# A change to a kernel

A Trainium2 kernel in Tile. Each change is traced through the code before it is run; then its result is given, and at the end why.

## The inputs

From the reference program:

~~~python
D_MODEL = 1024
BATCH = 1
SEQ = 256
DEPTH = 2
GRID_W = 64
CTX_LEN = 256
A_HEADS = 8
A_KV_HEADS = 2
A_HEAD_DIM = 64
A_WINDOW = 128
A_BLOCK = 128
ROPE_BASE = 10000.0
B_HEADS = 4
B_DK = 128
B_DV = 128
C_HEADS = 4
C_DK = 96
C_DV = 192
C_GATE_RANK = 16
C_GATE_TAU = 16.0
D_GROUPS = 4
D_GROUP_DIM = 64
CHUNK = 64
N_EXPERTS = 16
N_GROUPS = 4
E_PER_GROUP = N_EXPERTS // N_GROUPS
TOP_K = 2
D_FF = 512
N_EVEN = (DEPTH + 1) // 2
N_ODD = DEPTH // 2
A_Q = A_HEADS * A_HEAD_DIM
A_KV = A_KV_HEADS * A_HEAD_DIM
B_KW = B_HEADS * B_DK
B_VW = B_HEADS * B_DV
C_KW = C_HEADS * C_DK
C_VW = C_HEADS * C_DV
D_W = D_GROUPS * D_GROUP_DIM
IN_EVEN = A_Q + 2 * A_KV + 3 * B_KW + 2 * B_VW
MIX_EVEN = A_Q + B_VW
IN_ODD = 2 * C_KW + 2 * C_VW + 2 * C_GATE_RANK + D_W
MIX_ODD = C_VW + D_W
DEEPNORM_ALPHA = (2 * DEPTH) ** 0.25
DEEPNORM_BETA = (8 * DEPTH) ** -0.25
LN_EPS = 1e-5
NEG = -1e30
kernel_name = "hybrid_dit_swa_hgrn2_gla_fnet_moe"
_drawn_inputs = setup_inputs
def setup_inputs(seed: int = 0) -> dict:
    key = jax.random.key(seed)
    ks = jax.random.split(key, 24)
    f32 = jnp.float32
    D = D_MODEL
    def nrm(k, shape, scale):
        return jax.random.normal(k, shape, f32) * scale
    return {
        'x': nrm(ks[0], (BATCH, SEQ, D), 1.0),
        'c': nrm(ks[1], (BATCH, D), 1.0),
        'ctx': nrm(ks[2], (BATCH, CTX_LEN, D), 1.0),
        'c_ctx': nrm(ks[3], (D,), 1.0),
        'w_ada': nrm(ks[4], (DEPTH, D, 6 * D), 0.5 * D ** -0.5),
        'b_ada': nrm(ks[5], (DEPTH, 6 * D), 0.02),
        'ln_g': 1.0 + nrm(ks[6], (DEPTH, 2, D), 0.02),
        'ln_b': nrm(ks[7], (DEPTH, 2, D), 0.02),
        'w_in_even': nrm(ks[8], (N_EVEN, D, IN_EVEN), D ** -0.5),
        'attn_sink': nrm(ks[9], (N_EVEN, A_HEADS), 0.5),
        'hgrn_lb_logits': nrm(ks[10], (2, N_EVEN + 1, B_KW), 0.5),
        'hgrn_norm': 1.0 + nrm(ks[11], (N_EVEN, B_VW), 0.02),
        'w_out_even': nrm(ks[12], (N_EVEN, MIX_EVEN, D), DEEPNORM_BETA * MIX_EVEN ** -0.5),
        'w_in_odd': nrm(ks[13], (N_ODD, D, IN_ODD), D ** -0.5),
        'gla_gate_w': nrm(ks[14], (N_ODD, 2, C_GATE_RANK, C_KW), C_GATE_RANK ** -0.5),
        'gla_gate_b': nrm(ks[15], (N_ODD, 2, C_KW), 0.5),
        'gla_norm': 1.0 + nrm(ks[16], (N_ODD, C_VW), 0.02),
        'w_out_odd': nrm(ks[17], (N_ODD, MIX_ODD, D), DEEPNORM_BETA * MIX_ODD ** -0.5),
        'w_router': nrm(ks[18], (D, N_EXPERTS), D ** -0.5),
        'b_router': nrm(ks[19], (N_EXPERTS,), 0.01),
        'w_expert_gate': nrm(ks[20], (DEPTH, N_EXPERTS, D, D_FF), D ** -0.5),
        'w_expert_up': nrm(ks[21], (DEPTH, N_EXPERTS, D, D_FF), D ** -0.5),
        'w_expert_down': nrm(ks[22], (DEPTH, N_EXPERTS, D_FF, D), DEEPNORM_BETA * D_FF ** -0.5),
    }
def setup_inputs(seed=0):
    import zlib
    import numpy as np
    out = dict(_drawn_inputs(seed))
    spreads = {}
    factors = {'ctx': 3.476,
     'c_ctx': 2.684,
     'b_ada': 2.959,
     'attn_sink': 8.0,
     'hgrn_lb_logits': 3.048,
     'hgrn_norm': 33.391,
     'gla_gate_w': 5.016,
     'gla_gate_b': 3.971,
     'gla_norm': 45.571}
    for name, (base, spread) in spreads.items():
        noise = np.random.default_rng([zlib.crc32(name.encode()), seed]).standard_normal(out[name].shape)
        drawn = base * np.exp(spread * noise) if base else spread * noise
        out[name] = __import__('jax').numpy.asarray(drawn.astype(out[name].dtype))
    for name, factor in factors.items():
        out[name] = (out[name] * factor).astype(out[name].dtype)
    return out
~~~

## The kernel

This version passes the check below. Parts that the changes do not touch are left out, as marked.

~~~python
from contextlib import ExitStack, contextmanager
import numpy as np
import concourse.bass as bass
import concourse.tile as tile
from concourse import mybir
from concourse._compat import with_exitstack
FP = mybir.dt.float32
FR = mybir.dt.float32r
BF = mybir.dt.bfloat16
I32 = mybir.dt.int32
AF = mybir.ActivationFunctionType
OP = mybir.AluOpType
# ... lines 13 to 15 left out
D = 1024
# ... lines 17 to 20 left out
NW = 3
NX = 9
NR = 2 + NX + NW
NE_ = 4
DEPTH = 3
SEQ = [4 * (i % 4) + i // 4 for i in range(NE)]
def _consts():
# ... lines 28 to 30 left out
    def add(name, a):
# ... lines 32 to 37 left out
        parts.append(b)
# ... lines 39 to 66 left out
    same = (a // 64) == (b // 64)
# ... lines 68 to 105 left out
def hybrid_dit_kernel(ctx: ExitStack, tc: tile.TileContext, *aps, dbg=None, stop=99):
# ... lines 107 to 115 left out
    def pool(stack, name, bufs=1, side="left"):
        return stack.enter_context(tc.tile_pool(name=name, bufs=bufs, side=side, reuse_waits="tile"))
    cp = ctx.enter_context(tc.tile_pool(name="cp", bufs=1))
    wp = ctx.enter_context(tc.tile_pool(name="wp", bufs=NW))
    small = ctx.enter_context(tc.tile_pool(name="small", bufs=2))
    adap = ctx.enter_context(tc.tile_pool(name="adap", bufs=2))
    rp = ctx.enter_context(tc.tile_pool(name="rp", bufs=1, side="right", reuse_waits="tile"))
# ... lines 123 to 169 left out
    def load_w(src, k, n, pool=wp):
# ... lines 171 to 193 left out
    def norm_cols(lr):
# ... lines 195 to 198 left out
        yield
# ... lines 200 to 202 left out
        yield
    bz = cp.tile([128, 512], FP, name="bz")
    nc.gpsimd.memset(bz, 0.0)
    def ada_load(l, j, ring=None):
        src = w_ada[l][:, j * 512:(j + 1) * 512]
        ws = []
        for q in range(2):
            w = ring.tile([128, 4, 512]) if ring else wp.tile([128, 4, 512], FP, name="w", tag="w")
            nc.sync.dma_start(w, src[q * 512:(q + 1) * 512, :].rearrange("(k p) n -> p k n", p=128))
            ws.append(w)
        return ws, (l, j)
    def ada_part(ld):
        ws = ld[0]
# ... lines 216 to 222 left out
    def ada_col(l, j, ld=None):
        sb = adap.tile([128, 512], FP, name="adas", tag="adas")
        nc.scalar.copy(sb, ada_part(ld or ada_load(l, j)))
        ps = trt()
        for f in range(4):
            nc.tensor.matmul(ps[:, 2 * f:2 * f + 2], sb[:, f * 128:(f + 1) * 128], C("sel2"), start=True, stop=True,
                             skip_group_check=True)
        o = cols[:, l, SLOT[j // 2], (j % 2) * 4:(j % 2) * 4 + 4, :]
        nc.vector.tensor_tensor(o, ps[:, 0:8].rearrange("p (f r) -> p f r", r=2),
                                bcol[:, l, j, :, None].to_broadcast([128, 4, 2]), op=OP.add)
    def ada_row(l, j, dsts, add1=0.0, col=False, ld=None, bz_=None):
        ld = ld or ada_load(l, j)
# ... lines 235 to 239 left out
        yield
# ... lines 241 to 288 left out
    def ln_stats_act(a, junk):
# ... lines 290 to 293 left out
        nc.vector.tensor_scalar(mv[:, 1:2], sm[:, 0:1], -1.0 / D, None, op0=OP.mult)
        nc.vector.tensor_scalar(mv[:, 0:1], sm[:, 0:1], 1.0 / D, None, op0=OP.mult)
        nc.scalar.activation(junk, a, AF.Square, bias=mv[:, 1:2], accum_out=sm[:, 1:2])
        rstd_act(rs, sm[:, 1:2], 1.0 / D)
# ... lines 298 to 349 left out
    def affine_rows(p, l, i):
        g = p.tile([128, D], FP, name=f"lng{l}{i}")
        b = p.tile([128, D], FP, name=f"lnb{l}{i}")
# ... lines 353 to 370 left out
        ws = p.tile(shp, FP, name="rw0", bufs=1)
# ... lines 372 to 476 left out
            V.tensor_tensor(jt, ge[:, :, 0:NU], ge[:, :, 1:NU + 1], op=OP.subtract)
            V.scalar_tensor_tensor(rk, rj, -64.0, rk, op0=OP.mult, op1=OP.add)
            V.tensor_tensor(R, C("iota")[:, None, :].to_broadcast([128, 2, 64]),
                            rk[:, :, None].to_broadcast([128, 2, 64]), op=OP.is_equal)
            last = n == NB - 1
            if last:
                ci = self.p.tile([1, 2, 16], I32, name="rci")
                for q, w_ in enumerate((32, 64)):
                    V.tensor_scalar(ci[:, q], ps[0:1, 16:32], float(w_ - 1), None, op0=OP.add)
                    V.tensor_scalar(self.cni[:, q], ci[:, q], 5 + q, None, op0=OP.logical_shift_right)
                V.tensor_reduce(self.cni[:, 2, 0:1], self.cni[:, 1], axis=AX.X, op=OP.max)
            if self.l:
                gates(g)
                f = g[:, :, None]
            else:
                f = C(f"tok{NB}").rearrange("p (i b) -> p i b", i=2)[:, :, b:b + 1]
            V.tensor_tensor(jt, jt, f.to_broadcast([128, 2, NU]), op=OP.mult)
            V.tensor_tensor(Cm, OH[:, :, :, None].to_broadcast([128, 2, 16, NU]),
                            jt[:, :, None, :].to_broadcast([128, 2, 16, NU]), op=OP.mult)
            if self.l:
                for j in range(NU):
                    for o in (0, 64):
                        for i in range(2):
                            nc.tensor.matmul(self.tps[o:o + 64, j * 16:j * 16 + 16], R[:, i], Cm[:, i, :, j],
                                             start=n == 0 and i == 0 and j == 0, stop=last and i == 1,
                                             skip_group_check=True, tile_position=(0, o))
                if last:
                    V.tensor_copy(self.gt, self.tps[:, 0:16 * NU].rearrange("p (u e) -> p u e", u=NU))
                return
            for o in range(2):
                for i in range(2):
                    nc.tensor.matmul(self.tps[o * 64:o * 64 + 64, 0:8 * NU], R[:, i],
                                     Cm[:, i].rearrange("p e j -> p (e j)")[:, o::2], start=n == 0 and i == 0,
                                     stop=last and i == 1, skip_group_check=True, tile_position=(0, o * 64))
            if last:
                V.tensor_scalar(self.io[:, 1], self.tps[:, 0:8 * NU], float(NONE), None, op0=OP.add)
                V.tensor_scalar(self.io[:, 0], self.io[:, 1], NONE | (self.NT - 1), None, op0=OP.bitwise_and)
            gates(self.pw[:, :, b])
    def chunk_att(at, kt, qq, nb, d):
        ap = mmt()
        av = ap.rearrange("p (b t) -> p b t", b=4)
        msk = C("ub" if d else "uf").bitcast(u32)
        rng = []
        for i in range(4):
            ps, c0 = i * 32, (i // 2) * 64
            if (i % 2 == 0) != (d == 1):
                rng.append((ps, c0, c0 + 64))
            else:
                rng.append((ps, ps, ps + 32))
        for b in range(nb):
            for ps, lo, hi in rng:
                nc.tensor.matmul(av[ps:ps + 32, b, lo:hi], kt[:, b, ps:ps + 32], qq[:, b, 1, lo:hi], start=True,
                                 stop=True, skip_group_check=True, tile_position=(0, ps))
        for ps, lo, hi in rng:
            nc.vector.copy_predicated(at[ps:ps + 32, :, lo:hi],
                                      msk[ps:ps + 32, None, lo:hi].to_broadcast([32, nb, hi - lo]),
                                      av[ps:ps + 32, 0:nb, lo:hi])
    ORDER = ([0, 1, 2, 3, 4, 5, 6, 7], [3, 2, 1, 0, 7, 6, 5, 4])
    def mixer0(s0, sr):
        win = w_in_even[0]
        sc2 = rp.tile([128, 2, D], FP, name="sc2", tag="m", bufs=2)
        sh2 = rp.tile([128, 2, D], FP, name="sh2", tag="m", bufs=2)
        mA = pool(s0, "mA")
        g1 = mA.tile([128, 2, D], FP, name="g1")
        sx = ExitStack()
        mC = pool(sx, "mC", side="right")
        hx = mC.tile([128, 8, 512], FP, name="hx")
        qT = mC.tile([128, 4, 512], FP, name="qT")
        sm = s0.enter_context(ExitStack())
        m0 = pool(sm, "m0")
        zx = m0.tile([128, 4, D], FP, name="zx")
        z = zx.rearrange("p (d c) (e n) -> p d (c e) n", d=2, e=2)
        hqT, hi = hx[:, 0:4], hx[:, 4:8]
        gate = m0.tile([128, 4, 512], FP, name="gate")
        kT2 = [m0.tile([128, 2, 512], FR, name=f"kT{i}") for i in range(2)]
        v = m0.tile([128, 4, 128], FP, name="v")
        mk = m0.tile([128, 2, 128], BF, name="mk")
        idb = m0.tile([128, 128], BF, name="idb")
        snk = m0.tile([128, 8], FP, name="snk")
        def fill0():
# ... lines 557 to 562 stand in the diff
            xn, xT = zx, hx
            m2 = pool(sa, "m2", 2)
            sq_ = sa.enter_context(ExitStack())
            mq = pool(sq_, "mq0")
            att_c[0] = mq.tile([128, n1 - n0], FP, name="att_c")
            nc.scalar.dma_start(xn[:, 2:4, :], x[0].rearrange("(b p) n -> p b n", p=128))
            lds = [ada_load(0, j) for j in (2, 0)]
            nc.scalar.dma_start(xn[:, 0:2, :], ctxin[0].rearrange("(b p) n -> p b n", p=128))
            lds += [ada_load(0, j) for j in (3, 1)]
            for n, b in enumerate((2, 3, 0, 1)):
                normalize(xn[:, b, :], xn[:, b, :])
                xn_transpose(xT, xn[:, b, :], b)
                if n < 2:
                    ada_col(*lds[n][1], lds[n])
            modulate_split(0, xT, up, range(4))
            for ld in lds[2:]:
                ada_col(*ld[1], ld)
            wt = split_w(m2, win[:, 512:768], 8, 256)
            nc.sync.dma_start(att_c[0], cst_d[:, n0:n1])
            modulate_split(0, xT, up, range(4, 8))
            if "uT0" in dbg:
                ud = m1.tile([128, 8, 512], FP, name="ud")
                nc.vector.tensor_tensor(ud, up[0].bitcast(FP), up[1].bitcast(FP), op=OP.add)
                dump("uT0", ud)
            if stop < 1:
                return None
            row_bcast(snk, attn_sink[0:1, :])
            def feat(wt, o, dst_fn):
                ps = mmt()
                mm3(ps, lambda i, k: wt[i][:, k, o:o + 128], lambda i, k: up[i][:, k, :], 8)
                dst_fn(ps)
            def toks(wt, n, o, dst_fn, bp):
                ps = mmt()
                for i2 in range(2):
                    b = bp * 2 + i2
                    mm3(ps[:, i2 * n:(i2 + 1) * n], lambda i, k: up[i][:, k, b * 128:(b + 1) * 128],
                        lambda i, k: wt[i][:, k, o:o + n], 8)
                dst_fn(ps[:, 0:2 * n].rearrange("p (b n) -> p b n", b=2), bp)
            def rope(t):
                ps = trt()
                nc.tensor.matmul(ps[:, 0:256], C("perm"), t, start=True, stop=True)
                r = mq.tile([128, 256], FP, name="rot", tag="rot")
                nc.vector.tensor_tensor(r, ps[:, 0:256], C("sin"), op=OP.mult)
                nc.vector.tensor_tensor(t, t, C("cos"), op=OP.mult)
                nc.vector.tensor_tensor(t, t, r, op=OP.add)
            def low_bound():
                lr = mz.tile([4, 512], FP, name="lr")
                nc.scalar.dma_start(lr, lbl.rearrange("d i n -> (d i) n"))
                yield
                lt = trt()
                for q in range(4):
                    nc.tensor.transpose(lt[:, q * 4:q * 4 + 4], lr[:, q * 128:(q + 1) * 128], ident[0:4, 0:4])
                lc = mz.tile([128, 4, 2, 2], FP, name="lc")
                nc.vector.tensor_copy(lc, lt[:, 0:16].rearrange("p (q d i) -> p q d i", q=4, d=2))
                lm = mz.tile([128, 4, 2], FP, name="lm")
                nc.vector.tensor_tensor(lm, lc[:, :, :, 0], lc[:, :, :, 1], op=OP.max)
                for i in range(2):
                    nc.vector.tensor_tensor(lc[:, :, :, i], lc[:, :, :, i], lm, op=OP.subtract)
                nc.scalar.activation(lc, lc, AF.Exp)
                nc.vector.tensor_tensor(lm, lc[:, :, :, 0], lc[:, :, :, 1], op=OP.add)
                nc.vector.reciprocal(lm, lm)
                nc.vector.tensor_tensor(lm, lm, lc[:, :, :, 0], op=OP.mult)
                yield
                for d in range(2):
                    lp = mmt()
                    for q in range(4):
                        nc.tensor.matmul(lp[:, q * 128:(q + 1) * 128], lm[:, q, d:d + 1].to_broadcast([128, 128]), ident,
                                         start=True, stop=True, skip_group_check=True)
                    nc.scalar.copy(lb[:, d, :], lp)
                yield
            fl = fill0()
            kT = qT[:, 3, :]
            feat(wt, 0, lambda ps: nc.scalar.copy(kT, ps))
            rope(kT[:, 256:512])
            for kv in range(2):
                for hf in range(2):
                    nc.scalar.copy(kT2[0][hf * 64:hf * 64 + 64, kv, :], kT[kv * 64:kv * 64 + 64, :])
                for hf in range(2):
                    ks = slice(kv * 64, kv * 64 + 64)
# ... lines 642 to 703 left out
        with ExitStack() as sb:
            m2 = pool(sb, "m4", 2)
            tc.keep_in_program_order(nc.scalar.preload_act_table_set("natural_log_exp_and_others"))
            def att_scores(b, kv, rsum):
                W = 256 if b < 2 else 512
# ... lines 709 to 720 left out
                for g in range(4):
                    hh = kv * 4 + g
                    sp = mmt()
                    for i in range(2):
                        nc.tensor.matmul(sp[:, 0:W], Q[:, g, :], kT2[i][:, kv, 0:W], start=i == 0,
# ... lines 726 to 730 left out
                    nc.vector.tensor_reduce(nm[:, g:g + 1], sp[:, 0:W], axis=AX.X, op=OP.max)
                    nc.vector.tensor_scalar(nm[:, g:g + 1], nm[:, g:g + 1], snk[:, hh:hh + 1], -1.0, op0=OP.max,
                                            op1=OP.mult)
                    nc.scalar.activation(P[:, g, 0:W], sp[:, 0:W], AF.Exp, bias=nm[:, g:g + 1],
# ... lines 735 to 740 left out
            def att_values(b, Ps, ops):
                nk = 2 if b < 2 else 4
                for kb in range(nk):
                    pts = []
                    for kv in range(2):
# ... lines 746 to 749 left out
                        pts.append(m2.tile([128, 512], FP, name="pts", tag="pts", bufs=3))
# ... lines 751 to 755 left out
            def attention():
                for b in (2, 3, 0, 1):
                    rsum = m2.tile([128, 4, 2], FP, name="rsum", tag="rsum")
                    Ps = []
                    for kv in range(2):
                        Ps.append(att_scores(b, kv, rsum[:, :, kv]))
                        yield
# ... lines 763 to 774 left out
                    yield
            def hgrn(hd):
                hc = slice(hd * 128, hd * 128 + 128)
                qh, ats, Ss = [], [], []
                for d in range(2):
# ... lines 780 to 817 left out
                    yield
                    at = m2.tile([128, 4, 128], FP, name="at", tag="at")
# ... lines 820 to 835 left out
                    qh.append(qq)
                    ats.append(at)
                    Ss.append(S)
                    if d:
                        nc.vector.tensor_tensor(at, at, ats[0], op=OP.add)
                    yield
# ... lines 842 to 866 left out
                yield
            def side():
                for n in range(4):
                    next(fl, None)
                    yield
                router_prep(0, 2, m2)
                for _ in attention():
                    yield
                for _ in fl:
                    yield
# ... lines 877 to 898 left out
        for n in range(4):
            w = wp.tile([128, 8, 256], FP, name="w", tag="w")
# ... lines 901 to 909 left out
            wos.append(wo)
# ... lines 911 to 914 left out
        hx, hc = (rh.tile([128, 2, D], FP, name=n, tag=n) for n in ("hx", "hc"))
# ... lines 916 to 920 left out
        u_d = dr.tile([512, D], FP, name="u_d0")
        hT = wp.tile([128, 2, 8, 128], FP, name="w", tag="w")
        ub = wp.tile([128, 2, D], FP, name="w", tag="w")
        junk = po.tile([128, D], BF, name="junk")
# ... lines 925 to 943 left out
    def mixer1(s0, sr, h, rh, hc, y_d, pw, g2s, pre, ring):
# ... lines 945 to 954 left out
        def cols_w(o, n, ws=None):
# ... lines 956 to 965 left out
        with ExitStack() as sa:
            m1 = pool(sa, "n1")
            lnr = [m1.tile([128, D], FP, name=f"lnr{i}") for i in range(2)]
            gnb = m1.tile([128, 768], FP, name="gnb1")
            def y_load(b):
                yk = rp.tile([128, 2, D], FP, name="yk", tag="m", bufs=2)
# ... lines 972 to 975 left out
            def block(b, yk):
# ... lines 977 to 981 left out
                yield
                nc.vector.tensor_tensor(y, y, g2s[r], op=OP.mult)
                nc.vector.scalar_tensor_tensor(hb, hb, ALPHA, y, op0=OP.mult, op1=OP.add)
                yield
                scale_shift(hb, hb, lnr[0], lnr[1], ln_stats(hb))
                yield
# ... lines 988 to 991 left out
                yield
                xT = m1.tile([128, 8, 128], FP, name="xT1", tag="xT1", bufs=2)
                for q in range(2):
# ... lines 995 to 1006 left out
                    yield
                split(up[0][:, :, bs], up[1][:, :, bs], xT)
                yield
            def blocks(ba, bb, skew):
                ga, gb = block(ba, y_load(ba)), block(bb, y_load(bb))
                for _ in range(skew):
                    next(ga)
                    yield
                for _ in ga:
                    next(gb)
                    yield
                for _ in gb:
                    yield
            wt = cols_w(1568, 256, pre)
            for i in range(2):
                nc.sync.dma_start(lnr[i], (ln_g, ln_b)[i][0, 1:2, :].to_broadcast([128, D]))
# ... lines 1023 to 1048 left out
        free = hc.rearrange("p b n -> p (b n)")
# ... lines 1050 to 1060 left out
        g12 = rp.tile([128, 2, D], FP, name="g2", tag="g2")
        g2, g1 = g12[:, 0], g12[:, 1]
        IT = 1.0 / 16
        def kvr_w(i):
            o = 296 * i
            wt = cols_w(384 + o, 296)
            for b in range(4):
                toks(wt, 296, b, lambda ps, b: (nc.scalar.copy if b % 2 else nc.vector.tensor_copy)(
                    kvr[:, b, o:o + 296], ps))
                yield
        def decays():
# ... lines 1072 to 1075 left out
            for d in range(2):
                for b in (2, 3, 0, 1):
# ... lines 1078 to 1084 left out
                    yield
        def z_cols():
            wt = cols_w(2336, 256)
            for b in (2, 3):
                toks(wt, 256, b, lambda ps, b: nc.vector.tensor_copy(zz[:, b - 2, :], ps))
                yield
        def fourier():
            dft = wp.tile([128, _DFT.shape[1]], FP, name="w", tag="w")
            nc.sync.dma_start(dft, dft_d)
            for fc in range(2):
# ... lines 1095 to 1104 left out
                yield
        def gla(hd):
# ... lines 1107 to 1114 left out
            for d in range(2):
# ... lines 1116 to 1139 left out
                yield
# ... lines 1141 to 1143 left out
                yield
# ... lines 1145 to 1148 left out
                for n in range(7):
# ... lines 1150 to 1162 left out
                    if n in (3, 6):
                        yield
                qh.append(qq)
                ats.append(at)
                Ss.append(S)
# ... lines 1168 to 1186 left out
            for b in range(2):
                nc.vector.scalar_tensor_tensor(og[:, b, vc], ops[:, b * 192:(b + 1) * 192], rr[:, b:b + 1],
                                               gate[:, b, vc], op0=OP.mult, op1=OP.mult)
            yield
        def weave(*gens):
            gens = list(gens)
            while gens:
                for g in list(gens):
                    if next(g, gens) is gens:
                        gens.remove(g)
        def both(*gens):
            for g in gens:
                yield from g
        def ada_g():
            for j, t in ((4, g1), (5, g1), (10, g2), (11, g2)):
                yield from ada_row(1, j, [("rowc", t)])
                yield
        def prep():
            router_prep(1, 1, m2)
            yield
        for _ in kvr_w(3):
            pass
        weave(both(kvr_w(0), kvr_w(1)), decays())
        weave(gla(0), gla(3), both(kvr_w(2), z_cols()))
        weave(gla(1), gla(2), both(fourier(), ada_g(), prep()))
        mix = [rp.tile([128, 8, 256], FR, name=f"mix1{i}", tag="m", bufs=2) for i in range(2)]
        for k in range(6):
            tp = trt()
            for b in range(2):
                nc.tensor.transpose(tp[:, b * 128:(b + 1) * 128], og[:, b, k * 128:(k + 1) * 128], ident)
            split(mix[0][:, k, :], mix[1][:, k, :], tp[:, 0:256])
        fm_ = fm.rearrange("p (c n) -> p c n", c=2)
        split(mix[0][:, 6:8, :], mix[1][:, 6:8, :], fm_)
        if "mixT1" in dbg:
            mx = m2.tile([128, 8, 256], FP, name="mx1", bufs=1)
            nc.vector.tensor_tensor(mx, mix[0].bitcast(FP), mix[1].bitcast(FP), op=OP.add)
            dump("mixT1", mx)
        sm.close()
        wr_ = pool(sr, "wr1", side="right")
        ring.slots += [lambda sh, dt: wr_.tile(sh, dt, name="wx", tag="w", bufs=NE_)] * NE_
        ring.load_more(NE_)
        po = pool(s0, "po1")
        wos = []
        for n in range(4):
            w = load_w(w_out_odd[0][:, n * 256:(n + 1) * 256], 8, 256)
            wo = [po.tile([128, 8, 256], FR, name=f"wo1{i}", tag=f"wo{i}", bufs=4) for i in range(2)]
            split(wo[0], wo[1], w)
            wos.append(wo)
        lnr = affine_rows(po, 1, 0)
        hT = wp.tile([128, 2, 8, 128], FP, name="w", tag="w")
        rt = Router(1, 2, pool(s0, "rt1", 2))
        def first(n, b):
            bs, hb = slice(n * 128, n * 128 + 128), h[b]
            out_proj(h, b, lambda i, k: mix[i][:, k, bs], wos, g1, po)
            h_transpose(hT[:, n], hb)
            rt.logits(n, 0, hT[:, n])
            st = ln_stats(hb, True)
            scale_shift(hb, hb, *lnr, st)
            t = rt.normed(n, 0, st)
            return n, b, hb, ln_stats(hb, True), t
        uh, ul = (p.tile([128, 2, D], FR, name=f"u{i}", tag=t) for i, (p, t) in enumerate(((rh, "hc"), (wr_, "ul"))))
        def second(n, b, hb, st, t):
            rt.choose(n, n, 0, st, t)
            nb = small.tile([128, 1], FP, name="nb", tag="nb")
            nc.vector.scalar_tensor_tensor(nb, st[0], -1.0, st[1], op0=OP.mult, op1=OP.mult)
            for i in range(2):
                cs = slice(i * 512, i * 512 + 512)
                u = po.tile([128, 512], FP, name="opt", tag="opt", bufs=2)
                nc.scalar.activation(u, hb[:, cs], AF.Identity, bias=nb, scale=st[1])
                split(uh[:, n, cs], ul[:, n, cs], u)
        for a in [first(n, b) for n, b in enumerate((2, 3))]:
            second(*a)
        return g2, g1, rt, uh, ul
    class Ring:
        def __init__(self, l):
            self.l, self.slots, self.n, self.loads, self.W = l, [], 0, [], {}
            self.todo = []
            for e, before in zip(SEQ + [None], [None] + SEQ):
                self.todo += [(e, i, q) for i in range(2) for q in range(2) if e is not None]
# ... lines 1266 to 1275 stand in the diff
        def load_more(self, n, after=None):
            for e, i, q in self.todo[:n]:
                src = (w_gate, w_up, w_down)[i][self.l, e]
                k, m = (4, 512) if i < 2 else (2, 1024)
                w = self.tile([128, k, m])
                ins = nc.sync.dma_start(w, src[q * k * 128:(q + 1) * k * 128, :].rearrange("(k p) n -> p k n", p=128))
                self.loads.append(ins)
                for a in [after] + self.loads[-1 - DEPTH:-DEPTH]:
                    if a is not None:
                        tc.add_manual_dep(ins.ins, a.ins.name,
                                          mybir.DependencyInfo(mybir.DependencyClass.Sync, mybir.DependencyReason.DATA),
                                          reason="a short queue of loads")
                self.W.setdefault(e, []).append(w)
            del self.todo[:n]
    def zeros(ps, zb):
        nc.tensor.matmul(ps, zb, zb[:, None, :].to_broadcast([128, ps.shape[1] // 128, 128]), start=True, stop=True)
    def mid(hs, hp):
        nc.scalar.activation(hs, hp[0:64, :], AF.Silu)
        nc.vector.tensor_tensor(hs, hs, hp[64:128, :], op=OP.mult)
    def hpose(p, tp, hs, tag, o=0):
        r = hs.shape[0]
        for k in range(4):
            nc.tensor.transpose(tp[:, k * r:(k + 1) * r], hs[:, k * 128:(k + 1) * 128], ident[o:o + r, o:o + r])
        hT = p.tile([128, 4, r], FP, name="hT", tag=tag, bufs=1)
        nc.vector.tensor_copy(hT, tp[:, 0:4 * r].rearrange("p (k t) -> p k t", k=4))
        return hT
    def up(hp, xT, ws):
        for k in range(8):
            for i in range(2):
                nc.tensor.matmul(hp[i * 64:i * 64 + 64, :], xT(k), ws[2 * i + k // 4][:, k % 4, :],
                                 start=k == 0, stop=k == 7, skip_group_check=True, tile_position=(0, i * 64))
    def down(yp, hT, ws):
        for k in range(4):
            for n in range(2):
                nc.tensor.matmul(yp[n * 64:n * 64 + 64, :], hT[:, k, :],
                                 ws[4 + k // 2][:, k % 2, n * 512:(n + 1) * 512],
                                 start=k == 0, stop=k == 3, skip_group_check=True, tile_position=(0, n * 64))
    POOL, PE, ACT, DVE = (mybir.EngineType.Pool, mybir.EngineType.PE, mybir.EngineType.Activation,
                          mybir.EngineType.DVE)
    def moe0(s0, u_d, rt, ring):
        NT, NU, cni, io = rt.NT, rt.NU, rt.cni, rt.io
# ... lines 1317 to 1324 stand in the diff
        y_d = dr.tile([2 * NT, D], FP, name="y_d")
        xg = [xp_.tile([128, D], FP, name=f"xg{i}") for i in range(3)]
        xo_ = xp_.tile([128, D], FP, name="xo")
        xo = [xo_[0:64, :], xo_[64:128, :]]
        hs2 = [yo[64:128, i * 512:(i + 1) * 512] for i in range(2)]
        yss = [xp_.tile([128, D], FP, name=f"ys{i}") for i in range(2)]
        dc = xp_.tile([64, 2, 1], I32, name="dc")
        bzs = [xp_.tile([128, 512], FP, name=f"bz{i}") for i in range(2)]
        for i, t in enumerate(bzs):
            nc.vector.memset(t, 0.0)
            nc.scalar.dma_start(t[0:2, :], b_ada[0:1, (10 + i) * 512:(11 + i) * 512].to_broadcast([2, 512]))
        for t in xg + [xo_, yo] + yss:
# ... lines 1337 to 1343 stand in the diff
            return (trt if turn[0] % 2 else act)()
        def count(e, *engines):
            return nc.values_load(cni[0:1, 0, e:e + 1], engines=engines,
                                  skip_runtime_bounds_check_because="a count of at most NT tokens, for branches only")
        with ExitStack() as es:
            e2p = pool(es, "e4p0", 2)
            def gather(t, col):
                return nc.gpsimd.indirect_dma_start(out=t, out_offset=None, in_=u_d[:, :],
                                                    in_offset=bass.IndirectOffsetOnAxis(ap=col, axis=0),
                                                    bounds_check=NT - 1, oob_is_err=False)
            def scatter(ys, dcol):
                nc.gpsimd.indirect_dma_start(out=y_d[:, :],
                                             out_offset=bass.IndirectOffsetOnAxis(ap=dcol, axis=0),
                                             in_=ys, in_offset=None, bounds_check=2 * NT - 1, oob_is_err=False)
            def xpose(xt):
                xT = e2p.tile([128, 8, 128], FP, name="xT", tag="xT")
                for q in range(2):
                    xp = trt()
                    for k in range(4):
                        kk = q * 4 + k
                        nc.tensor.transpose(xp[:, k * 128:(k + 1) * 128], xt[:, kk * 128:(kk + 1) * 128], ident)
                    (nc.vector.tensor_copy if q else nc.scalar.copy)(xT[:, q * 4:q * 4 + 4, :],
                                                                    xp.rearrange("p (k t) -> p k t", k=4))
                return [xT[:, :, 0:64], xT[:, :, 64:128]]
            def chunks(xT):
                return lambda k: xT[:, k, :]
            def rows_out(ys, yp):
                for n in range(2):
                    ns, rs_ = slice(n * 512, n * 512 + 512), slice(n * 64, n * 64 + 64)
                    (nc.vector.tensor_copy if n else nc.scalar.copy)(ys[:, ns], yp[rs_, :])
            NP = NU // 2
            def gathers(n):
                e = SEQ[n]
                return gather(xg[n % 3], io[:, 0, e * NP:e * NP + 1])
            def gather3(n):
                e = SEQ[n]
                with tc.If(count(e, POOL) > 4):
                    gather(xo[n % 2], io[0:64, 0, e * NP + 1:e * NP + 2])
            def scatters(e, ys):
                scatter(ys, io[:, 1, e * NP:e * NP + 1])
                with tc.If(count(e, POOL) > 4):
                    scatter(yo[0:64, :], io[0:64, 1, e * NP + 1:e * NP + 2])
            def unit_up(m, ws):
                xp = act()
                xT2 = e2p.tile([128, 8, 64], FP, name="xT2", tag="xT2", bufs=1)
                for k in range(8):
                    nc.tensor.transpose(xp[:, k * 64:(k + 1) * 64], xo[m][:, k * 128:(k + 1) * 128],
                                        ident[m * 64:m * 64 + 64, m * 64:m * 64 + 64])
                nc.vector.tensor_copy(xT2, xp.rearrange("p (k t) -> p k t", k=8))
                hp2 = bank()
                up(hp2, chunks(xT2), ws)
                mid(hs2[m], hp2)
            def unit_down(m, ws):
                hT2 = hpose(e2p, bank(), hs2[m], "hT2", 64)
                yp2 = bank()
                down(yp2, hT2, ws)
                rows_out(yo[0:64, :], yp2)
            def first_up(n, xT, nu):
                ws = W[SEQ[n]]
                hp = [mmt() for _ in range(2)]
                hs = e2p.tile([128, 512], FP, name="hs", tag="hs", bufs=2)
                zeros(hp[1], zb)
                up(hp[0], chunks(xT[0]), ws)
                with tc.If(nu > 2):
                    up(hp[1], chunks(xT[1]), ws)
                    with tc.If(nu > 4):
                        unit_up(n % 2, ws)
                for j in range(2):
                    mid(hs[j * 64:j * 64 + 64, :], hp[j])
                return hs
            def then_down(n, hT, nu):
                e = SEQ[n]
                ws = W.pop(e)
                ys = yss[n % 2]
                yp = [mmt() for _ in range(2)]
                down(yp[0], hT[0], ws)
                rows_out(ys[0:64, :], yp[0])
                with tc.If(nu > 2):
                    down(yp[1], hT[1], ws)
                    rows_out(ys[64:128, :], yp[1])
                    with tc.If(nu > 4):
                        unit_down(n % 2, ws)
                scatters(e, ys)
                load_more(6)
            def large():
                with tc.If(nc.values_load(cni[0:1, 2, 0:1], min_val=1, max_val=NU) > 3):
# ... lines 1430 to 1438 stand in the diff
                                unit_up(0, ws)
                                unit_down(0, ws)
                                scatter(yo[0:64, :], dc[:, 1])
                            unit(1, slice(e * NP + 1, e * NP + 2))
                            with tc.If(nv > 4):
                                with tc.For_i(2, NP, 1) as jv:
# ... lines 1445 to 1451 stand in the diff
            for n in range(NE + 1):
                before = hs
                if n < NE:
                    if n + 2 < NE:
                        gathers(n + 2)
                    if n + 1 < NE:
                        gather3(n + 1)
                    nus[n] = count(SEQ[n], PE, ACT, DVE)
                    hs = first_up(n, xTs.pop(0), nus[n])
                if n:
                    hT = hpose(e2p, bank(), before, "hT")
                    hT = [hT[:, :, 0:64], hT[:, :, 64:128]]
                if n + 1 < NE:
                    xTs.append(xpose(xg[(n + 1) % 3]))
# ... lines 1466 to 1477 stand in the diff
            for ld in lds[2:]:
                ada_col(*ld[1], ld)
        return y_d, [g2[:, 0], g2[:, 1]], pre
    def moe1(s0, us, ul, rt, g2, ys, ring):
        NT, NU, cni, r1, gt = rt.NT, rt.NU, rt.cni, rt.r1, rt.gt
        NB = len(us)
        nx = NX + 1 - len(ring.slots)
        wx = pool(s0, "wx1")
        ring.slots += [lambda sh, dt: wx.tile(sh, dt, name="wx", tag="w", bufs=nx)] * nx
        ring.slots += [lambda sh, dt: rp.tile(sh, dt, name="wm", tag="m", bufs=2)] * 2
        ring.slots += [lambda sh, dt: wp.tile(sh, dt, name="w", tag="w")] * NW
        W, load_more = ring.W, ring.load_more
        ep = pool(s0, "e3p1")
        zb = ep.tile([128, 128], BF, name="zb")
        nc.vector.memset(zb, 0.0)
        io1 = ep.tile([128, 64], FP, name="io1")
        nc.vector.tensor_scalar(io1, C("iota"), 1.0, None, op0=OP.add)
        Y = ep.tile([128, 2, D], FR, name="Y")
        load_more(nx + 2 + NW)
        accs = [[mmt() for _ in range(2)] for _ in us]
        turn = [0]
        def bank():
            turn[0] += 1
            return (trt if turn[0] % 2 else act)()
        def select(sel, e0, step, j=0):
            r = r1[:, :, e0::step] if step else r1[:, :, e0:e0 + 1]
            shp = [128, NB, r.shape[2], 64]
            if j:
                for b in range(NB):
                    nc.vector.tensor_scalar(sel[:, b, 0], io1, float(64 * j), r1[:, b, e0:e0 + 1], op0=OP.add,
                                            op1=OP.is_equal)
            else:
                nc.vector.tensor_tensor(sel, io1[:, None, None, :].to_broadcast(shp), r[:, :, :, None].to_broadcast(shp),
                                        op=OP.is_equal)
        def columns(ps, k, sel):
            for b in range(NB):
                for i, u in enumerate((us[b], ul[b])):
                    nc.tensor.matmul(ps, u[:, k * 128:(k + 1) * 128], sel[:, b].rearrange("p e s -> p (e s)"),
                                     start=b == 0 and i == 0, stop=b == NB - 1 and i == 1, skip_group_check=True)
        with ExitStack() as es:
            e2p = pool(es, "e4p1")
            def half_group(sel, q):
                xT = e2p.tile([128, 4, 256], FP, name="xT", tag="xT", bufs=3)
                for c in range(2):
                    ps = bank()
                    for i in range(2):
                        columns(ps[:, i * 256:(i + 1) * 256], q * 4 + c * 2 + i, sel)
                    for i in range(2):
                        k = q * 4 + c * 2 + i
                        s1, s0_ = cols[:, 1, 3, k, 0:1], cols[:, 1, 2, k, 0:1]
                        o, src = xT[:, c * 2 + i, :], ps[:, i * 256:(i + 1) * 256]
                        if i:
                            nc.scalar.activation(o, src, AF.Identity, bias=s0_, scale=s1)
                        else:
                            nc.vector.tensor_scalar(o, src, s1, s0_, op0=OP.mult, op1=OP.add)
                return xT
            def seats(sel):
                ps = bank()
                wT = e2p.tile([128, 2, 256], FR, name="wT", tag="wT", bufs=2)
                for m in range(2):
                    for b in range(NB):
                        s = sel[:, b, 2 * m:2 * m + 2].rearrange("p e s -> p (e s)").bitcast(FP)
                        nc.tensor.transpose(ps[:, m * 256 + b * 128:m * 256 + (b + 1) * 128], s, ident)
                nc.vector.tensor_copy(wT, ps.rearrange("p (m t) -> p m t", m=2))
                return wT
            def group(g):
                sel = e2p.tile([128, NB, 4, 64], FR, name="sel", tag="sel")
                select(sel, g, 4)
                a = half_group(sel, 0)
                yield
                b = half_group(sel, 1)
                G[g] = a, b, seats(sel)
                yield
            def row_out(y, yp, e, j, n):
                rs_ = slice(n * 64, n * 64 + 64)
                nc.vector.scalar_tensor_tensor(y, yp[rs_, :], gt[rs_, j, e:e + 1], g2[rs_, n * 512:(n + 1) * 512],
                                               op0=OP.mult, op1=OP.mult)
            def parts(halves=(slice(0, D),)):
                for cs in halves:
                    split(Y[:, 0, cs], Y[:, 1, cs], ys[:, cs])
# ... lines 1558 to 1609 left out
            for n in range(NE + 1):
                if n < NE:
                    e = SEQ[n]
                    ws = W[e]
# ... lines 1614 to 1630 left out
                if n:
                    e = SEQ[n - 1]
                    ws = W.pop(e)
                    o = (n - 1) % 2 * 64
                    y = ys[o:o + 64, :]
# ... lines 1636 to 1649 left out
                    load_more(6)
            in_order(start, (PE, ACT, DVE))
            with tc.If(nc.values_load(cni[0:1, 2, 0:1], min_val=1, max_val=NU) > 2):
                for e in range(NE):
                    nv = nc.values_load(cni[0:1, 1, e:e + 1], min_val=0, max_val=NU)
                    with tc.If(nv > 2):
                        ring.todo.extend((e, i, q) for i in range(3) for q in range(2))
                        load_more(6)
                        ws = W.pop(e)
# ... lines 1659 to 1678 left out
    with ExitStack() as s0:
        ring = Ring(1)
        g2, g1, rt, uh, ul = mixer1(s0, sr, h, rh, hc, y_d, rt.pw, g2, pre, ring)
    with ExitStack() as s0:
        accs, last = moe1(s0, *([u[:, b, :] for b in range(2)] for u in (uh, ul)), rt, g2, g1, ring)
        lnr = ring.tile([128, 2, D])
        for i, eng in enumerate((nc.sync, nc.scalar)):
            eng.dma_start(lnr[:, i, :], (ln_g, ln_b)[i][1, 1:2, :].to_broadcast([128, D]))
# ... lines 1687 to 1694 left out
        m1, r1 = ln_stats_act(h1, pc.tile([128, D], BF, name="junk"))
# ... lines 1696 to 1708 left out
def kernel(**inputs):
# ... lines 1710 to 1714 left out
    for name, a in feed:
        arrays[f"in_{name}_dram"] = a
        args.append(nc.dram_tensor(f"in_{name}_dram", a.shape, mybir.dt.from_np(a.dtype), kind="ExternalInput").ap())
    args.append(nc.dram_tensor("out_0_dram", (1, 256, 1024), FP, kind="ExternalOutput").ap())
# ... lines 1719 to 1722 left out
~~~

## The check

Each version is built for the chip and then run in the instruction-level simulator with its race detector on. The run must end, and the outputs must be finite and agree with the reference within bounds. A version can fail by a data race, a semaphore race, a deadlock, NaN or inf, wrong values, a read of memory that it has not written, or a refusal by the build. The simulator fills memory that was never written with NaN and refuses most reads of bytes that still belong to an earlier tile. Tile gives a tile its slot at its first write; tiles of one tag take their slots in the order in which the code first writes them, while other ready work may be reordered; a deadlock over slots is found when the kernel is built.

## Change 1, to the kernel above

~~~diff
--- before.py
+++ after.py
@@ -557,6 +557,9 @@
             rc = ("rowc", "rowx")
             for j, t, add1 in ((4, g1, 0.0), (5, g1, 0.0), (6, sh2, 0.0), (7, sh2, 0.0), (8, sc2, 1.0), (9, sc2, 1.0)):
                 yield from ada_row(0, j, [(rc[r], t[:, r]) for r in range(2)], add1, j // 2 in SLOT)
+            for j in (6, 7, 8, 9):
+                ada_col(1, j)
+                yield
         with ExitStack() as sa:
             m1 = pool(sa, "m1")
             up = [m1.tile([128, 8, 512], FR, name=f"uT{i}") for i in range(2)]
@@ -1266,10 +1269,10 @@
                 self.todo += [(before, 2, q) for q in range(2) if before is not None]
         @contextmanager
         def others(self, n):
-            kept, self.slots, self.n = (self.slots, self.n), [self.slots[(self.n + i) % len(self.slots)]
+            kept, self.W, self.loads, self.slots, self.n = (self.W, self.loads, self.slots, self.n), {}, [], [self.slots[(self.n + i) % len(self.slots)]
                                                               for i in range(len(self.slots) - n)], 0
             yield
-            self.slots, self.n = kept
+            self.W, self.loads, self.slots, self.n = kept
         def tile(self, shape, dt=FP):
             self.n += 1
             return self.slots[(self.n - 1) % len(self.slots)](shape, dt)
@@ -1317,8 +1320,8 @@
         nx = NX - len(ring.slots)
         wx = pool(s0, "wx0")
         ring.slots += [lambda sh, dt: wx.tile(sh, dt, name="wx", tag="w", bufs=nx)] * nx
+        ring.slots += [lambda sh, dt: wp.tile(sh, dt, name="w", tag="w")] * NW
         ring.slots += [lambda sh, dt: rp.tile(sh, dt, name="wm", tag="m", bufs=2)] * 2
-        ring.slots += [lambda sh, dt: wp.tile(sh, dt, name="w", tag="w")] * NW
         W, load_more = ring.W, ring.load_more
         xp_ = pool(s0, "e3p0")
         yo = xp_.tile([128, D], FP, name="yo")
@@ -1337,7 +1340,7 @@
             nc.gpsimd.memset(t, 0.0)
         zb = xp_.tile([128, 128], BF, name="zb")
         nc.vector.memset(zb, 0.0)
-        load_more(nx)
+        load_more(nx - 1)
         turn = [0]
         def bank():
             turn[0] += 1
@@ -1430,9 +1433,9 @@
                     for e in range(NE):
                         nv = nc.values_load(cni[0:1, 1, e:e + 1], min_val=0, max_val=NU)
                         with tc.If(nv > 3):
-                            ring.todo.extend((e, i, q) for i in range(3) for q in range(2))
+                            ring.todo[:0] = [(e, i, q) for i in range(3) for q in range(2)]
                             load_more(6)
-                            ws = W.pop(e)
+                            ws = ring.W.pop(e)
                             def unit(o, col):
                                 nc.vector.tensor_copy(dc, io[o * 64:o * 64 + 64, :, col])
                                 gather(xo[0], dc[:, 0])
@@ -1445,7 +1448,10 @@
                                     for o in range(2):
                                         unit(o, bass.ds(jv + e * NP, 1))
             nus = {}
-            load_more(2 + NW, [gathers(n) for n in range(2)][0])
+            f = [gathers(n) for n in range(2)][0]
+            with ring.others(nx - 1):
+                large()
+            load_more(3 + NW, f)
             gather3(0)
             xTs = [xpose(xg[0])]
             hs = None
@@ -1466,12 +1472,8 @@
                 if n:
                     then_down(n - 1, hT, nus[n - 1])
             g2 = rp.tile([128, 2, D], FP, name="g2", tag="g2")
-            lds = [ada_load(l, j, ring) for l, j in ((0, 10), (0, 11), (1, 2), (1, 0))]
-            with ring.others(8):
-                large()
-            lds += [ada_load(1, j, ring) for j in (3, 1)]
+            lds = [ada_load(l, j, ring) for l, j in ((0, 10), (0, 11), (1, 2), (1, 0), (1, 3), (1, 1))]
             pre = [load_w(w_in_odd[0][q * 512:(q + 1) * 512, 1568:1824], 4, 256) for q in range(2)]
-            lds += [ada_load(1, j, ring) for j in (6, 7, 8, 9)]
             for ld, bz_ in zip(lds, bzs):
                 for _ in ada_row(*ld[1], [(("rowc", "rowx")[r], g2[:, r]) for r in range(2)], ld=ld, bz_=bz_):
                     pass
~~~

### Trace

1. The hunks.
- `fill0`: four `ada_col(1, j)` for j = 6..9 are added. Each takes two `wp` tag "w" tiles, one `adas`, one `mmt()` bank and one `trt()` bank, and writes `cols[:, 1, SLOT[j // 2], ...]`.
- `Ring.others`: also swaps `W` for `{}` and `loads` for `[]`.
- `moe0` slots: the three `wp` lambdas now precede the two `rp` tag "m" lambdas.
- `load_more(nx)` becomes `load_more(nx - 1)`.
- `large`: new entries go to the front of `ring.todo`; `ws` comes from `ring.W`.
- `large()` moves before the expert loop under `others(nx - 1)`; `load_more(3 + NW, f)` follows it.
- After the loop: six `ada_load` on the ring, the loads for (1, 6..9) are gone.

2. New `ada_col` calls. `ada_col(l, j)` with `ld=None` calls `ada_load(l, j)`, two [128, 4, 512] FP tiles of 8 KiB per partition in `wp`, `bufs=NW` = 3. Both are read by `ada_part` inside the same call with no `yield` between, so they are released before the generator hands back. They run from the `next(fl, None)` calls of `mixer0` that come before `side`. With three slots, one other live "w" tile fits beside them. What else is held in `wp` there is in lines left out. The operands: ScalarE copies from PSUM to SBUF, the matmul writes `trt()`, and the VectorE add has one PSUM input, `ps`. All legal. `cols[:, 1, 3]` and `cols[:, 1, 2]` are read in `half_group` of `moe1`, long after this write. The writer of `bcol[:, 1]` is not printed.

3. Ring arithmetic. Let s be `len(ring.slots)` on entry to `moe0`; `nx = NX - s`. After the three additions the length is s + nx + 3 + 2 = 14, equal to `NR = 2 + NX + NW`. Indices 0..8 are early and `wx` slots, 9..11 `wp`, 12..13 `rp`. Any early loads would be in lines left out. Writing n0 for `ring.n` on entry, after `load_more(nx - 1)` n = n0 + nx − 1. With n0 = s this is 8. `load_more(3 + NW)` then adds 6, giving 14, the same total as nx + 2 + NW before. So the stream of loads is not shifted against the experts.

4. Order of slots in the loop. Loads 0..3 are gate/up of SEQ[0], 4..7 gate/up of SEQ[1], 8..9 down of SEQ[0], 10..13 gate/up of SEQ[2]. `then_down(0)` loads 14..19 into indices 0..5: 0..3 belong to SEQ[0], done, and 4..5 are read by `first_up(1)`, written earlier in the same trip. Middle trip: `then_down(1)` loads 20..25 into indices 6..11, holding loads 6..11, whose readers `first_up(1)`, `then_down(0)` and `first_up(2)` all precede. The swap of `wp` and `rp` changes only which pool backs 9..13; each tag's count of lambdas still equals its `bufs`. The total is 16 × 6 = 96 loads, so n ends at 96, index 96 mod 14 = 12.

5. `others(nx - 1)`. It keeps 14 − (nx − 1) slots starting at index n. With n = 8: index 8 (`wx`), 9..11 (`wp`), 12..13 (`rp`) are the first six, and for s > 0 further ones wrap to 0... Does `large` ever reach the wrapped ones, which hold live weights? Each e takes six tiles and the inner `self.n` runs on: e = 0 takes 0..5, e = 1 takes 6..11 modulo the length 6 + s. For s = 0 the list has exactly six slots and every expert reuses the six free ones. For s > 0, e = 1 would ask for slot 0, live until `first_up(0)`, which follows the `If`. Any lines that would fill the layer-0 ring early are left out; the printed early fill, `ring.load_more(NE_)`, is in `mixer1` for `Ring(1)` only. On the printed lines the six are free: `wx` has `bufs=nx` with nx − 1 taken, so one slot rotates, written at e and released after `unit_down` before e + 1.

6. Are `wp` and `rp` free at that point? `sc2`, `sh2` (tag "m", 2 slots) and `hT`, `ub` (tag "w") of `mixer0` are read before `u_d` is complete and need nothing from `large`. Their releases precede the loads in program order, so no cycle forms.

7. `W`, `todo`, `loads`. The local `W` is the dict bound at `W, load_more = ring.W, ring.load_more`. Inside `others`, `self.W.setdefault` fills the fresh dict and `ring.W.pop(e)` takes exactly six tiles in order gate, gate, up, up, down, down, as `up` and `down` index them. The outer dict keeps SEQ[0] and SEQ[1]'s partial lists untouched and is restored. `todo[:0]` puts six entries first, `del self.todo[:n]` removes the same six. `loads = []` means the first three inner loads get no chain: `[x][-4:-3]` is empty. Afterwards `self.loads[-4:-3]` names load 5, outside the `If`, and `f` is also outside it, so no manual edge crosses the conditional.

8. What does `large` read now that it runs first? `cni[0:1, 2, 0:1]` and `cni[0:1, 1]` are written under `last` in the router, `io` likewise. `gather(xo[0], dc[:, 0])` follows the copy into `dc`. `xo_` and `yo` are written by `nc.gpsimd.memset(t, 0.0)` before. `hs2[0]` is `yo[64:128, 0:512]`, written by `mid` before `hpose` reads it. `xT2`, `hT2` are fresh tiles. Nothing depends on the expert loop.

9. `y_d` writes. `large` scatters units from `o = 1` of column `e * NP + 1` upward; the loop scatters column `e * NP` and rows `0:64` of column `e * NP + 1`. The destination indices are distinct seats, so the order swap does not change values. All are writes to the one tile `y_d` from a pool, tracked by Tile. `gather3(0)` rewrites `xo[0]` after `large` read it: a tracked write-after-read across the end of the block. The Trainium skill, "DMA: Bandwidth & Descriptors", says DMAs are not ordered by their queue, so against the gathers of `large` into `xo[0]`, too, the order rests on Tile's waits on `xo_`.

10. After the loop. The twelve ring tiles take indices 12, 13 (`rp`), then 0..9, one `wp` at index 9. `pre` takes two `wp` tiles through `load_w`: 1 + 2 = 3 = NW. This is what the slot swap buys; in the old order indices 12, 13 would have been `wp`. The earlier `wp` tiles are loads 93..95: load 93 (index 9) is up of SEQ[15], 94..95 are down of SEQ[15] at indices 10, 11, all released by `then_down(15)`. The `rp` pair is consumed by `ada_row(0, 10)` with `bzs[0]`, before `yk` of `mixer1` needs tag "m". `lds[2:]` is the four loads (1, 2), (1, 0), (1, 3), (1, 1), and the `wp` tile of (1, 1) is read by the last `ada_col`, which does not need `pre`.

11. Removed block. The dropped loads (1, 6..9) took their `ada_col` with them; step 2 supplies those columns. No wait rested on them. No pool grows.

12. Weighing. No fault follows from the printed lines. The riskiest new access is the six loads of `large` into the ring before the loop, closed by `load_more(nx - 1)` leaving one `wx` slot and `others(nx - 1)` starting at it. The open risks are a slot deadlock at build, from s > 0 in step 5 or `wp` pressure in step 2, both in lines left out. The forecast is a pass.

Verdict before the run: it passes the check (chance of passing: 66 in 100).

### Result

The version deadlocked.

~~~text
DeadlockException: Deadlock detected!
Tile wx_4495 (needed by I-4479, BassTileConditionalBlock from kernel.py::1432) is waiting for a slot of tag 'w' of pool 'wx0' (bufs=9); only 8 of that tag's slots are held (by wx_4440, wx_4442, wx_4444, wx_4446, wx_4448, wx_4450, wx_4452, wx_4454), but this control-flow block can't start until as many are free as its body uses.
If the tiles on a line above must be live at the same time, raise bufs= for their tag or give some of them another tag.
  line 1721, in kernel: with tile.TileContext(nc) as tc:
~~~

## Trying a fix

The block at line 1432 is the outer `tc.If` of `large`. Tag 'w' of `wx0` has `bufs=9`, so `nx` is 9. The eight held tiles match `load_more(nx - 1)`, whose readers all follow the block, so they cannot be released before it. One slot is free, yet the block waits until as many are free as its body uses. The sixteen experts take one `wx` tile each; the build evidently counts more than one, so step 5's single rotating slot does not satisfy it. Moving `large()` before the loop under `others(nx - 1)` set this off. A repair can keep the block's `wx` tiles out of the tag that holds the live weights. Splitting the ninth slot off keeps the early loads. `wp` and `rp` lend `large` every slot of their tags.

~~~diff
--- before.py
+++ after.py
@@ -1320,5 +1320,6 @@
         nx = NX - len(ring.slots)
         wx = pool(s0, "wx0")
-        ring.slots += [lambda sh, dt: wx.tile(sh, dt, name="wx", tag="w", bufs=nx)] * nx
+        ring.slots += [lambda sh, dt: wx.tile(sh, dt, name="wx", tag="w", bufs=nx - 1)] * (nx - 1)
+        ring.slots += [lambda sh, dt: wx.tile(sh, dt, name="wy", tag="wy", bufs=1)]
         ring.slots += [lambda sh, dt: wp.tile(sh, dt, name="w", tag="w")] * NW
         ring.slots += [lambda sh, dt: rp.tile(sh, dt, name="wm", tag="m", bufs=2)] * 2
~~~

Ring index 8 becomes the only user of a one-slot tag, free when the block starts and reused by each expert after the last. The ring keeps 14 slots and `wx0` keeps nine of 8 KiB per partition, so its space does not grow. The remaining risk is that `wp` or `rp` still holds an earlier tile whose release waits behind the block, or a fault after the build that this deadlock hid. Both look less likely than a pass. Chance of passing: 76 in 100.

The patched version passed the check.

The run confirms that a tag of its own for ring index 8 removes the deadlock, and that sixteen `wy` tiles can pass through one slot inside the block. It does not show how many `wx` slots the build had counted for it; the patched version was not run on a chip. The patch cures the fault and gives up no part of the change; a tile at ring index 8 can now take only the one `wy` slot. The try put the hold on the eight tiles down to their readers following the block in the code. That order alone does not hold them, since other ready work may be reordered: the conditional in `first_up` that reads these weights also uses `xo_` and `yo`, which the block writes. No other printed place needs it.

## Why change 1 failed

The deciding rule comes from the message: a control-flow block that first writes tiles of a tag starts only when as many of that tag's slots are free as its body uses for them. The count is taken per tag, so live weights in the same tag count against the block even where each inner tile could follow the last.

In the passing kernel `large()` ran after the expert loop had released its weights, under `others(8)`. Four `ada_load` calls stood before it and their readers after it, with six of their eight tiles in tag 'w' of `wx0`. Those readers are not the expert loop's conditionals, and that version builds, so readers that follow the block in the code are not by themselves a deadlock. Nothing printed shows a hazard in the dataflow itself.

On a chip. The build stops while the instructions are being ordered, so no program exists and nothing reaches a chip.

The trace in hindsight. Step 5 went wrong: "`wx` has `bufs=nx` with nx − 1 taken, so one slot rotates, written at e and released after `unit_down` before e + 1." It treated the body of the `If` as straight-line code and did not check what the block needs at entry.

The exact count demanded at entry is not printed, so the step should have stayed open. The patched version shows that one slot can rotate inside the body when its tag holds nothing else; what failed was sharing the tag with eight tiles read only after the block.

Step 12 took the same single `wx` slot as closing the risk. It did leave a slot deadlock at build open, but neither of the two sources it gave was the cause: s was 0, and the slot was of `wx0`, not of `wp`. The fault lay in the case s = 0, which step 5 had cleared.

Step 10 has a false detail: load 93 is down of SEQ[14], not up of SEQ[15].

To carry over. When a conditional block that allocates pool tiles is moved ahead of the readers of tiles of the same tag, count the tag's free slots at the block's entry against those its body uses, which need not be one for each tile it creates (the body of the patched version takes forty-eight `wp` tiles from three slots and sixteen `wy` tiles from one); a single free slot rotating inside the body, with the other eight of its tag held past the block, was not enough here.
